# A change to a kernel

A Trainium2 kernel in raw Bass for eight cores. Each change is traced through the code before it is run; then its result is given, and at the end why.

## The inputs

From the reference program:

~~~python
D_MODEL = 2048
BATCH = 1
SEQ = 16384
DEPTH = 1
DEC_BATCH = 4
DEC_SEQ = 2048
PAST_LEN = 128
ATTN_WIDTH = D_MODEL // 2
HEAD_DIM = 64
N_HEADS = ATTN_WIDTH // HEAD_DIM
POOL_WIDTH = D_MODEL - ATTN_WIDTH
POOL_WINDOWS = (2, 4, 8, 16)
N_POOL_GROUPS = len(POOL_WINDOWS)
POOL_GROUP = POOL_WIDTH // N_POOL_GROUPS
DILATED_PATTERNS = ((128, 1), (512, 4), (2048, 16))
D_FF = 4 * D_MODEL
IN_WIDTH = 3 * ATTN_WIDTH + POOL_WIDTH
EPS = 1e-6
NEG = -1e30
kernel_name = "hybrid_dilated_attn_multiscale_pool_encoder"
def setup_inputs(seed: int = 0) -> dict:
    key = jax.random.key(seed)
    ks = jax.random.split(key, 11)
    f32 = jnp.float32
    x_prompt = jax.random.normal(ks[0], (BATCH, SEQ, D_MODEL), f32)
    x_sample = jax.random.normal(ks[1], (DEC_BATCH, DEC_SEQ, D_MODEL), f32)
    ln1_g = 1.0 + 0.02 * jax.random.normal(ks[2], (DEPTH, D_MODEL), f32)
    w_in = jax.random.normal(ks[3], (DEPTH, D_MODEL, IN_WIDTH), f32) * D_MODEL ** -0.5
    pool_w = jax.random.normal(ks[4], (DEPTH, N_POOL_GROUPS, POOL_GROUP, POOL_GROUP), f32) * POOL_GROUP ** -0.5
    pool_scale = 1.0 + 0.1 * jax.random.normal(ks[5], (DEPTH, POOL_WIDTH), f32)
    w_out = jax.random.normal(ks[6], (DEPTH, D_MODEL, D_MODEL), f32) * D_MODEL ** -0.5
    ln2_g = 1.0 + 0.02 * jax.random.normal(ks[7], (DEPTH, D_MODEL), f32)
    w1 = jax.random.normal(ks[8], (DEPTH, D_MODEL, D_FF), f32) * D_MODEL ** -0.5
    w2 = jax.random.normal(ks[9], (DEPTH, D_FF, D_MODEL), f32) * D_FF ** -0.5
    final_g = 1.0 + 0.02 * jax.random.normal(ks[10], (D_MODEL,), f32)
    return {"x_prompt": x_prompt, "x_sample": x_sample, "ln1_g": ln1_g, "w_in": w_in,
            "pool_w": pool_w, "pool_scale": pool_scale, "w_out": w_out, "ln2_g": ln2_g,
            "w1": w1, "w2": w2, "final_g": final_g}
~~~

## The kernel

This version passes the check below. Parts that the changes do not touch are left out, as marked.

~~~python
import contextlib
import numpy as np
import concourse.bass as bass
import concourse.mybir as mybir
from concourse.bass_utils import run_bass_kernel_spmd
F32 = mybir.dt.float32
BF16 = mybir.dt.bfloat16
U8 = mybir.dt.uint8
AF = mybir.ActivationFunctionType
ALU = mybir.AluOpType
D = 2048
DFF = 8192
EPS = 1e-6
NCORES = 8
KB = 1024
# ... lines 16 to 20 left out
NSTEP = 96
NSTEPS = 3 * NSTEP
NPAIR = 24
KINDS = (16, 1, 4)
def step_of(i):
    u, r = divmod(i, NSTEP)
# ... lines 27 to 35 stand in the diff
        done += WEIGHT.get(ev[0], 0)
        while k < len(space) and done * (sum(space) + 1) >= due * total:
            out.append(("AT", first + k))
            k += 1
            due += space[k] if k < len(space) else 0
    assert k == len(space), (first, k)
    return out
def stage_projection():
    evs = [("X", 0, c) for c in range(4)] + [("X", 1, 0), ("X", 1, 1)]
    def keys(s, following):
        for m in range(8):
            evs.extend([("K", s, m, 0), ("K", s, m, 1)])
            if m == 3:
                evs.extend([("S", s), ("R", s)])
            if m % 2 == 1 and following and (s or m in (3, 5)):
                evs.append(("X", s + 1, m // 2 if s else (m + 1) // 2))
    def values(s, following):
        for j in range(4):
            for n in range(2):
                evs.extend([("V", s, j, n, 0), ("V", s, j, n, 1)])
            if following:
                evs.append(("X", s + 1, j))
    def queries(u):
        for m in range(8):
            for half in range(2):
                evs.extend([("Q", u, m, half, 0), ("Q", u, m, half, 1)])
# ... lines 62 to 66 left out
    for s in range(2, 10):
# ... lines 68 to 71 left out
        values(s, own_end)
        if s == 8:
            evs.append(("XH",))
# ... lines 75 to 91 stand in the diff
        for half in range(2):
            a.append(("OP", u, m, half, 0))
            if last:
# ... lines 95 to 100 stand in the diff
        for f in range(32):
            for half in range(2):
                a += [("F1", u, 32 * hf + f, half, 0), ("F1", u, 32 * hf + f, half, 1)]
                if fn and f >= 8 and not hf:
                    a.append(fn.pop(0))
# ... lines 106 to 108 left out
        for m in range(16):
            for half in range(2):
                for p in range(4):
                    a.append(("F2", u, hf, m, half, p))
                    if p == 1 and hf and last:
                        a.append(("SQ2", u) + last)
                last = (m, half)
# ... lines 116 to 139 stand in the diff
    return out, len(p1)
ORDER, P1_LEN = program_order()
SPLIT = {"K": 2, "Q": 2, "V": 2, "U": 2, "OP": 2, "F1": 2, "F2": 4}
ON_ACT = ("V", "S", "R", "SH", "MX", "F1", "S2", "SF")
ON_DVE = ("K", "Q", "UH", "U", "OP", "F2")
def group_of(ev):
    return ev[:-1] if ev[0] in SPLIT else ev
def count_groups():
    no, bk, before, evicted = {}, {}, {}, {}
    turn = {}
    n = {"act": 0, "dve": 0}
    for pos, ev in enumerate(ORDER):
        if ev[0] not in ON_ACT and ev[0] not in ON_DVE:
            continue
        g = group_of(ev)
        if g not in no:
# ... lines 156 to 160 left out
            evicted[g] = (e, n[e])
            turn[bk[g]] = evicted[g]
        if pos < P1_LEN:
            end1 = (len(no), dict(n))
    return no, bk, before, evicted, end1
NO, BANK, BEFORE, EVICTED, END1 = count_groups()
def count_x():
    uses = {}
    for pos, ev in enumerate(ORDER):
        g = group_of(ev)
        if ev[0] in ("OP", "F2", "FN") and g not in uses:
# ... lines 172 to 175 left out
def count_w():
    tiles, first, last = {}, {}, {}
    for pos, ev in enumerate(ORDER):
# ... lines 179 to 190 left out
NWR = 6
# ... lines 192 to 205 left out
    def wait_ge(self, s, v):
        if v > 0 and self.seen.get(s.name, 0) < v:
            self.seen[s.name] = v
            self.e.wait_ge(s, v)
def build_program():
    nc = bass.Bass("TRN2", target_bir_lowering=False)
    def din(name, shape, dt=F32):
        return nc.dram_tensor(name, list(shape), dt, kind="ExternalInput").ap()
# ... lines 214 to 220 left out
    wtab_d = din("wtab", [8, 128, 1536])
    g1_d, g2_d, gf_d = din("g1", [128, 16]), din("g2", [128, 16]), din("gf", [128, 16])
    wq_d, wk_d, wu_d = din("wq", [8, 128, 2048]), din("wk", [8, 128, 2048]), din("wu", [8, 128, 2048])
    wv_d = din("wv", [2, 4, 128, 2048])
# ... lines 225 to 238 left out
    WTB = dsc("WTB", [8, 128, 1536], BF16)
# ... lines 240 to 242 left out
    def view(off, shape, dt):
        n = 1
        for v in shape[1:]:
            n *= v
        nbytes = n * (4 if dt == F32 else 2)
        assert off % 4 == 0 and off + nbytes <= TOP, (off, nbytes)
        ap = arena[:, off:off + nbytes].bitcast(dt)
        if len(shape) == 3:
            ap = ap.rearrange("p (a b) -> p a b", b=shape[2])
        elif len(shape) == 4:
            ap = ap.rearrange("p (a b c) -> p a b c", b=shape[2], c=shape[3])
        return ap
# ... lines 255 to 269 left out
    WQ = view(0, [128, 8, 16, 128], BF16)
# ... lines 271 to 274 left out
    WK = view(64 * KB, [128, 8, 16, 128], BF16)
# ... lines 276 to 281 left out
    WV = view(148 * KB, [128, 2, 16, 512], BF16)
# ... lines 283 to 285 left out
    WU = view(0, [128, 8, 16, 128], BF16)
    hU = [view(32 * KB + 16 * KB * k, [128, 16, 512], BF16) for k in range(3)]
    UTW = 1040
    ut = [view(80 * KB + 4160 * k, [128, UTW], F32) for k in range(2)]
    sa = view(80 * KB + 8320, [128, UTW], F32)
    xh = view(96 * KB, [128, 16, 48], F32)
    sqh = view(99 * KB, [128, 16, 48], F32)
# ... lines 293 to 304 stand in the diff
    tt = [view(130 * KB + 2 * KB * k, [128, 512], F32) for k in range(2)]
    sq = [view(134 * KB + 2 * KB * k, [128, 512], F32) for k in range(2)]
    rl = [view(138 * KB + 2 * KB * k, [128, 512], F32) for k in range(2)]
# ... lines 308 to 318 left out
    pt = [view(o + 2 * KB * k, [128, 1024], BF16) for k in range(NPT)]; o += 2 * KB * NPT
    rc = view(o, [128, 1024], F32); o += 4 * KB
    aost = view(o, [128, 1024], BF16); o += 2 * KB
# ... lines 322 to 328 stand in the diff
    c_wtb = sem("c_wtb")
    wk_ld, wq_ld, wu_ld = sems("wk_ld", 8), sems("wq_ld", 8), sem("wu_ld")
    wv_ld = sems("wv_ld", 2)
    x_ld = sems("x_ld", 2)
    sq_rdy, h_rdy, acc_op = sem("sq_rdy"), sem("h_rdy"), sem("acc_op")
    dn = sem("dn")
# ... lines 335 to 346 left out
    uh_cp, pl_d, pl_p = sem("uh_cp"), sem("pl_d"), sem("pl_p")
    mx_st = sems("mx_st", 2)
# ... lines 349 to 355 left out
    w_ld = sems("w_ld", NWR)
# ... lines 357 to 363 left out
    def evicted(q, g):
        e, n = EVICTED[g]
        q.wait_ge(ev_act if e == "act" else ev_dve, n)
    def end_of_projection(q):
        q.wait_ge(dn, END1[0])
        q.wait_ge(ev_act, END1[1]["act"])
        q.wait_ge(ev_dve, END1[1]["dve"])
    def free_h(s):
        if s in (2, 4):
            return NO["Q", s // 2, 7, 1] + 1
        return NO["V", s, 3, 1] + 1
# ... lines 375 to 389 left out
    for g in NO:
# ... lines 391 to 398 left out
    for g in XUSE:
        if g[0] == "OP" and g[2] > 0:
            nas += 1
            SQNO[g] = len(SQFREE)
            SQFREE.append((0, nas))
        elif g[0] == "F2" and g[2] == 1 and g[3] > 0:
            naf += 1
            SQNO[g] = len(SQFREE)
            SQFREE.append((1, naf))
    def sq_free(q, n):
        if n >= 2:
            which, count = SQFREE[n - 2]
# ... lines 411 to 417 stand in the diff
    def score_ops(i):
        u, hp, st, d, part = step_of(i)
        K, Q = kt[hp % 2], qt[hp % 2]
        Q16 = Q.rearrange("p h (c i) -> p h c i", i=64)
        ops = []
        if d == 1:
            for v in (2 * part, 2 * part + 1):
                S = bank(v % 2).rearrange("p (h c i) -> p h c i", h=2, i=16)
                if v == 0:
                    ops.append((K[:, 960 + 1024:960 + 1152], Q16[:, :, :, 56:64], S[:, :, :, 0:8]))
                    ops.append((K[:, 960:960 + 128], Q16[:, :, :, 0:8], S[:, :, :, 8:16]))
                else:
                    ops.append((K[:, 960 + 128 * v:960 + 128 * v + 128], Q16[:, :, :, 8 * (v - 1):8 * (v + 1)], S))
        elif d == 4:
            c = part
            Qr = Q[:, :, (c % 2) * 512:(c % 2) * 512 + 512].rearrange("p h (r w i) -> p w h r i", w=2, i=64)[:, c // 2]
            def keys(k):
                b = 768 + 512 * k + c
                return K[:, b:b + 509:4]
            S = bank(0).rearrange("p (h r i) -> p h r i", h=2, i=64)
            ops.append((keys(2), Qr[:, :, :, 32:64], S[:, :, :, 0:32]))
            ops.append((keys(0), Qr[:, :, :, 0:32], S[:, :, :, 32:64]))
            ops.append((keys(1), Qr, bank(1).rearrange("p (h r i) -> p h r i", h=2, i=64)))
        else:
            for ci in range(4):
                c = 2 * part + ci % 2 + 8 * (ci // 2)
                q0 = (c % 2) * 512 + (c // 2) * 64
                ops.append((K[:, c:c + 2033:16], Q[:, :, q0:q0 + 64],
                            bank(0)[:, 128 * ci:128 * ci + 128].rearrange("p (h i) -> p h i", h=2)))
            for c2 in range(2):
                c = 2 * part + c2
                two = Q16.rearrange("p h (b a c) i -> p h b a c i", b=2, a=2)[:, :, c2, :, part, :]
                ops.append((K[:, 2048 + c:2048 + c + 1017:8], two,
                            bank(1)[:, 256 * c2:256 * c2 + 256].rearrange("p (h a i) -> p h a i", h=2, a=2)))
        return ops
    def value_ops(i):
# ... lines 454 to 456 left out
        for hl in range(2):
            vc = slice(128 * hl, 128 * hl + 128)
            if d == 1:
                for v in (2 * part, 2 * part + 1):
                    for c2 in range(2):
                        at = 512 * (v % 2) + 256 * hl + 128 * c2
                        pv = P[:, at:at + 128]
# ... lines 464 to 478 left out
            else:
# ... lines 480 to 483 left out
                for c2 in range(2):
                    at = 512 + 256 * c2 + 128 * hl
# ... lines 486 to 489 left out
    def pe_program(e):
        q = Engine(e)
        def products(i):
# ... lines 493 to 502 left out
            for v, p, hl, c2, out in value_ops(i):
                if st == 0 and n:
                    q.wait_ge(o_rdy, 2 * (n - 1) + hl + 1)
                ins = e.matmul(out, lhsT=v, rhs=p, start=(st == 0 and (hl, c2) not in begun), stop=True,
                               skip_group_check=True)
                begun.add((hl, c2))
            ins.then_inc(pv_done, 1)
        def score(i):
# ... lines 511 to 518 left out
            for keys, queries, out in score_ops(i):
                ins = e.matmul(out, lhsT=keys, rhs=queries, start=True, stop=True, skip_group_check=True)
            ins.then_inc(sc_full, 1)
# ... lines 522 to 527 left out
        for ev in ORDER:
# ... lines 529 to 542 left out
            ins = None
            if kind == "K":
                s, m = ev[1:3]
                q.wait_ge(wk_ld[m], 16)
                for kc in range(8 * part, 8 * part + 8):
                    if kc % 4 == 0:
                        q.wait_ge(h_rdy, 4 * s + kc // 4 + 1)
                    ins = e.matmul(out, lhsT=WK[:, m, kc, :], rhs=hh_p[s % 2][:, kc, :],
                                   start=(kc == 0), stop=(kc == 15))
            elif kind == "Q":
                u, m, half = ev[1:4]
                q.wait_ge(wq_ld[m], 16)
                for kc in range(8 * part, 8 * part + 8):
                    ins = e.matmul(out, lhsT=WQ[:, m, kc, :], rhs=hh_p[half][:, kc, :],
                                   start=(kc == 0), stop=(kc == 15))
            elif kind == "V":
                s, j, n = ev[1:4]
                q.wait_ge(wv_ld[n], 64)
                for kc in range(8 * part, 8 * part + 8):
                    ins = e.matmul(out, lhsT=hh_p[s % 2][:, kc, 128 * j:128 * j + 128], rhs=WV[:, n, kc, :],
                                   start=(kc == 0), stop=(kc == 15))
            elif kind == "S":
                q.wait_ge(acc_op, 8 * (ev[1] + 1))
                ins = e.matmul(out, lhsT=ones_f[:], rhs=acc, start=True, stop=True)
            elif kind == "R":
                for j in range(4):
                    ins = e.matmul(out[:, j:j + 1], lhsT=acc[:, 128 * j:128 * j + 128],
                                   rhs=ones_f[:, 0:1], start=True, stop=True)
            elif kind == "SH":
                q.wait_ge(acch_op, 4)
                ins = e.matmul(out[:, 0:48], lhsT=ones_f[:], rhs=acch, start=True, stop=True)
            elif kind == "UH":
# ... lines 575 to 577 left out
                for kc in range(16):
                    ins = e.matmul(out[:, 0:48], lhsT=WU[:, m, kc, :], rhs=hh[:, kc, :],
                                   start=(kc == 0), stop=(kc == 15))
            elif kind == "U":
# ... lines 582 to 584 left out
                for kc in range(8 * part, 8 * part + 8):
                    ins = e.matmul(out, lhsT=WU[:, m, kc, :], rhs=hU[t % 3][:, kc, :],
                                   start=(kc == 0), stop=(kc == 15))
            elif kind == "MX":
                G, dtl, half = ev[1:4]
                q.wait_ge(pw_ld, 16)
                q.wait_ge(pl_p, 2 * G + 2)
                for cc in range(2):
                    ins = e.matmul(out, lhsT=pw[:, G % 4, cc, 128 * dtl:128 * dtl + 128],
                                   rhs=pooled[(2 * G + cc) % 4][:, 512 * half:512 * half + 512],
                                   start=(cc == 0), stop=(cc == 1))
            elif kind == "OP":
                u, m, half = ev[1:4]
                t = WNO["WO", u, m]
                q.wait_ge(w_ld[t % NWR], 16 * (t // NWR + 1))
                order = list(range(8, 16)) + list(range(8))
# ... lines 601 to 607 stand in the diff
                t = WNO["W1", u, f]
                q.wait_ge(w_ld[t % NWR], 16 * (t // NWR + 1))
                for kc in range(8 * part, 8 * part + 8):
# ... lines 611 to 617 stand in the diff
                q.wait_ge(as_op, 30 * (u + 1))
                ins = e.matmul(out, lhsT=ones_f[:], rhs=accs[half], start=True, stop=True)
            elif kind == "F2":
# ... lines 621 to 623 left out
                q.wait_ge(w_ld[t % NWR], 16 * (t // NWR + 1))
                for k in range(8 * part, 8 * part + 8):
                    if m == 0:
                        q.wait_ge(a_rdy, F1NO["F1", u, 32 * hf + k, half] + 1)
                    ins = e.matmul(out, lhsT=wr[t % NWR][:, k % 16, :], rhs=aT(u, k, half),
                                   start=(k == 0), stop=(k == 31))
            elif kind == "SF":
                u, half = ev[1:3]
                q.wait_ge(af_op, 30 * (u + 1))
                ins = e.matmul(out, lhsT=ones_f[:], rhs=accf[half], start=True, stop=True)
            if part == SPLIT.get(kind, 1) - 1:
                ins.then_inc(dn, 1)
    def act_program(e):
# ... lines 637 to 648 left out
        for ev in ORDER:
# ... lines 650 to 653 left out
            if kind == "X":
                n = 4 * ev[1] + ev[2]
                q.wait_ge(x_ld[n % 2], 16 * (n // 2 + 1))
                for k in range(2):
                    t = 2 * n + k
                    if t >= 2:
                        q.wait_ge(acc_op, sums_of(t - 2))
# ... lines 661 to 674 left out
            elif kind == "S":
                q.wait_ge(dn, NO[g] + 1)
                e.activation(out=lnrow, in_=bank(BANK[g]), func=AF.Ln, scale=1.0 / D,
                             bias=epsc[0:128, 0:1]).then_inc(ev_act, 1)
            elif kind == "R":
                s = ev[1]
                q.wait_ge(dn, NO[g] + 1)
                e.activation(out=lnr, in_=bank(BANK[g])[:, 0:4], func=AF.Ln, scale=1.0 / D,
                             bias=epsc[0:128, 0:1]).then_inc(ev_act, 1)
                evicted(q, ("S", s))
                if s >= 2:
                    evicted(q, ("Q", s // 2 - 1, 7, 1) if s - 2 < 6 else ("K", s - 2, 7))
# ... lines 687 to 689 left out
                evicted(q, g)
                e.activation(out=rv[:, 4 * s:4 * s + 4], in_=lnr, func=AF.Exp, scale=-0.5).then_inc(rv_rdy, 1)
            elif kind == "V":
                s, j, n = ev[1:4]
                vt = 4 * s + j
                q.wait_ge(dn, NO[g] + 1)
# ... lines 696 to 701 left out
                e.activation(out=vst[vt % 2][:, 8 * n:8 * n + 8, 0:64],
                             in_=bank(BANK[g]).rearrange("p (a b) -> p a b", b=64), func=AF.Copy,
                             scale=rv[:, vt:vt + 1]).then_inc(ev_act, 1)
            elif kind == "SH":
                q.wait_ge(dn, NO[g] + 1)
                e.activation(out=acch, in_=bank(BANK[g])[:, 0:48], func=AF.Ln, scale=1.0 / D,
                             bias=epsc[0:128, 0:1]).then_inc(ev_act, 1)
                evicted(q, g)
                e.activation(out=rh, in_=acch, func=AF.Exp, scale=-0.5).then_inc(rh_rdy, 1)
            elif kind == "MX":
                G, dtl, half = ev[1:4]
                mo = 2 * G + dtl
                q.wait_ge(dn, NO[g] + 1)
                if half == 0:
                    end_of_projection(q)
                    q.wait_ge(c_ld[3], 16)
                    q.wait_ge(mx_st[mo % 2], 16 * (mo // 2))
                e.activation(out=mxs[mo % 2][:, 512 * half:512 * half + 512], in_=bank(BANK[g]), func=AF.Copy,
                             scale=psc[:, mo % 8:mo % 8 + 1]).then_inc(ev_act, 1)
            elif kind == "SQ1":
# ... lines 722 to 724 left out
                evicted(q, g)
                if m == 0:
                    q.wait_ge(c_ld[1], 16)
                    if u:
                        evicted(q, ("F2", u - 1, 1, 15, 1))
# ... lines 730 to 741 stand in the diff
                u, m, half = ev[1:4]
                g = ("F2", u, 1, m, half)
                x = xk(m, half) if u == 2 else xb[XUSE[g] % NXB]
# ... lines 745 to 753 left out
                    e.dma_start(out=X2D[u, m, half], in_=x).then_inc(xb_st[XUSE[g] % NXB], 16)
            elif kind == "F1":
                n = F1NO[g]
# ... lines 757 to 762 stand in the diff
                buf = accs[half] if kind == "S2" else accf[half]
                q.wait_ge(dn, NO[g] + 1)
                e.activation(out=buf, in_=bank(BANK[g]), func=AF.Ln, scale=1.0 / D,
                             bias=epsc[0:128, 0:1]).then_inc(ev_act, 1)
                evicted(q, g)
# ... lines 768 to 771 left out
    def dve_program(e):
        q = Engine(e)
        adds = 0
# ... lines 775 to 785 left out
        for ev in ORDER:
# ... lines 787 to 790 left out
            if kind == "X":
# ... lines 792 to 794 left out
                if s >= 2:
                    q.wait_ge(dn, free_h(s - 2))
                    if s < 8:
                        q.wait_ge(hb_st[s % 2], 16 * (s // 2))
                for k in range(4):
                    ins = e.tensor_scalar(out=hh_p[s % 2][:, 4 * c + k, :], in0=xc[n % 2][:, k, :],
                                          scalar1=g1[:, 4 * c + k:4 * c + k + 1], scalar2=None, op0=ALU.mult)
                ins.then_inc(h_rdy, 1)
                for k in range(2):
                    t = 2 * n + k
                    q.wait_ge(sq_rdy, t + 1)
                    if t % 8:
                        q.wait_ge(acc_op, sums_of(t) - 1)
                        e.tensor_tensor(out=accw, in0=sqx[0] if t % 8 == 1 else accw, in1=sqx[k],
                                        op=ALU.add).then_inc(acc_op, 1)
                if c == 3:
                    q.wait_ge(acc_op, 8 * s + 7)
                    if s:
                        q.wait_ge(dn, NO["R", s - 1] + 1)
                    e.tensor_tensor(out=acc, in0=accw[:, 0, :], in1=accw[:, 1, :], op=ALU.add).then_inc(acc_op, 1)
            elif kind == "K":
                s, m = ev[1:3]
                q.wait_ge(dn, NO[g] + 1)
# ... lines 818 to 830 left out
            elif kind == "Q":
                u, m, half = ev[1:4]
                n = 8 * u + m
                q.wait_ge(dn, NO[g] + 1)
# ... lines 835 to 851 left out
            elif kind == "V":
# ... lines 853 to 855 left out
                if copies:
                    evicted(q, g)
# ... lines 858 to 867 left out
            elif kind == "XH":
                q.wait_ge(xh_ld, 16)
                for kc in range(16):
                    ins = e.tensor_scalar(out=hh[:, kc, :], in0=xh[:, kc, :], scalar1=g1[:, kc:kc + 1],
                                          scalar2=None, op0=ALU.mult)
                ins.then_inc(hh_rdy, 1)
            elif kind == "UH":
                q.wait_ge(dn, NO[g] + 1)
                q.wait_ge(rh_rdy, 1)
                e.tensor_tensor(out=uh[:, ev[1], :], in0=bank(BANK[g])[:, 0:48], in1=rh,
                                op=ALU.mult).then_inc(ev_dve, 1)
            elif kind == "U":
                u, m, half = ev[1:4]
                n = 8 * u + m
                t = ut[n % 2]
                q.wait_ge(dn, NO[g] + 1)
                q.wait_ge(ru_ld[u % 2], 16 * (u // 2 + 1))
                if half == 0 and n >= 2:
                    q.wait_ge(pl_p, n - 1)
                e.tensor_tensor(out=t[:, 8 + 512 * half:520 + 512 * half], in0=bank(BANK[g]), in1=rrU[u % 2][:, half, :],
                                op=ALU.mult).then_inc(ev_dve, 1)
                if half == 0:
# ... lines 890 to 910 stand in the diff
                        adds += 1
                    q.wait_ge(pl_d, adds)
                    if n >= 4:
                        q.wait_ge(dn, NO["MX", (n - 4) // 2, 1, 1] + 1)
                    e.scalar_tensor_tensor(out=pooled[n % 4], in0=mean, scalar=1.0 / w, in1=t[:, 8:1032],
                                           op0=ALU.mult, op1=ALU.subtract).then_inc(pl_p, 1)
# ... lines 917 to 934 left out
            elif kind == "OP":
                k = XUSE[g]
                q.wait_ge(dn, NO[g] + 1)
                q.wait_ge(xb_ld[k % NXB], 16 * (k // NXB + 1))
                e.tensor_tensor(out=xb[k % NXB], in0=bank(BANK[g]), in1=xb[k % NXB], op=ALU.add).then_inc(ev_dve, 1)
            elif kind == "F2":
                u, hf, m, half = ev[1:5]
                n = F2NO[g]
                q.wait_ge(dn, NO[g] + 1)
# ... lines 944 to 963 left out
    def pool_program(e):
        q = Engine(e)
        tiles = 0
        def weight_tile(t):
            if t >= NWR:
                q.wait_ge(dn, WLAST[t - NWR])
            key = WLIST[t]
            if key[0] == "WO":
                src = wo_d[key[2]]
            elif key[0] == "W1":
                src = w1_d[key[2]]
            else:
                src = w2_d[key[2], key[3], key[4]]
            e.dma_start(out=wr[t % NWR], in_=src.rearrange("p (a b) -> p a b", b=128)).then_inc(w_ld[t % NWR], 16)
        def add_keys(n):
# ... lines 979 to 983 left out
            e.dma_start(out=KT[2 * k:2 * k + 2, :, r:r + 512].rearrange("m p r -> p m r"), in_=kdup[n % 2],
                        accum_op=ALU.add).then_inc(ka_st[n % 2], 16)
        def add_values(vt):
# ... lines 987 to 991 left out
            r = ROW_L3 + 512 * (s - 6) + 128 * j
            e.dma_start(out=VA[r:r + 128, :], in_=vdup[n % 2], accum_op=ALU.add).then_inc(va_st, 16)
        e.memset(ones_f[:], 1.0).then_inc(c_one, 1)
# ... lines 995 to 1000 stand in the diff
            g = group_of(ev)
            whole = kind not in SPLIT or ev[-1] == SPLIT[kind] - 1
            if kind == "X" and ev[1:] == (1, 3):
# ... lines 1004 to 1016 stand in the diff
                    add_values(4 * s - 1)
            elif kind == "V" and ev[3:] == (0, 0):
                s, j = ev[1:3]
# ... lines 1020 to 1024 left out
                if s in (6, 7):
                    m = 4 * (s - 6) + j
                    q.wait_ge(dn, NO["Q", 2, 7, 1] + 1)
                    e.dma_start(out=WU[:, m], in_=wu_d[m].rearrange("p (a b) -> p a b", b=128)).then_inc(wu_ld, 16)
            elif kind == "XH":
                q.wait_ge(sqh_rdy, 1)
                for k, w in enumerate((8, 4, 2, 1)):
                    q.wait_ge(acch_op, k)
                    o = acch.unsqueeze(1) if w == 1 else sqh[:, 0:w, :]
                    e.tensor_tensor(out=o, in0=sqh[:, 0:w, :], in1=sqh[:, w:2 * w, :], op=ALU.add).then_inc(acch_op, 1)
                q.wait_ge(acc_op, 80)
# ... lines 1036 to 1040 left out
            elif kind == "UH" and ev[1] == 7:
                evicted(q, g)
                for t in range(NWR):
                    weight_tile(t)
                tiles = NWR
            elif kind == "SQ1" and ev[2] > 0:
# ... lines 1047 to 1051 left out
                e.tensor_tensor(out=accs[half], in0=accs[half], in1=sq[SQNO[g] % 2], op=ALU.add).then_inc(as_op, 1)
            elif kind == "SQ2" and ev[2] > 0:
# ... lines 1054 to 1057 left out
                e.tensor_tensor(out=accf[half], in0=accf[half], in1=sq[SQNO["F2", u, 1, m, half] % 2],
                                op=ALU.add).then_inc(af_op, 1)
            elif kind == "F1" and whole:
                u, f, half = ev[1:4]
                n = F1NO[g]
                evicted(q, g)
                if f == 0 and half == 0:
                    q.wait_ge(dn, NO["U", 2, 7, 1] + 1)
                if f % 32 == 0 and (u or f):
                    before = ("F2", u, 0, 15, 1) if f else ("F2", u - 1, 1, 15, 1)
                    q.wait_ge(dn, NO[before] + 1)
                if f % 32 == 16:
                    q.wait_ge(dn, NO["OP", u, 15, 1] + 1)
                e.tensor_tensor(out=aT(u, f, half), in0=rl[n % 2], in1=rl[n % 2], op=ALU.mult).then_inc(a_rdy, 1)
            elif kind == "F2" and whole:
                u, hf, m, half = ev[1:5]
                k, n = XUSE[g], F2NO[g]
                evicted(q, g)
                q.wait_ge(xb_ld[k % NXB], 16 * (k // NXB + 1))
                o = xb[k % NXB]
                if u == 2 and hf == 1:
# ... lines 1079 to 1081 left out
                    q.wait_ge(dn, NO["F1", 2, 63, 1] + 1)
                e.tensor_tensor(out=o, in0=xb[k % NXB], in1=tt[n % 2], op=ALU.add).then_inc(xa_rdy, 1)
            while whole and g in NO and tiles >= NWR and tiles < len(WLIST) and WLAST[tiles - NWR] <= NO[g] + 1:
                weight_tile(tiles)
                tiles += 1
    def sp_program(e):
        q = Engine(e)
        def x_chunk(n):
# ... lines 1090 to 1095 stand in the diff
            evicted(q, ("K", s, 7))
            rows = [HOME[SEQ[s] // 2] + 512 * (s % 2)]
            if s in (4, 5):
                rows.append(ROW_R2 + 512 * (s % 2))
# ... lines 1100 to 1106 left out
        def store_values(vt):
            s, j = vt // 4, vt % 4
            evicted(q, ("V", s, j, 1))
# ... lines 1110 to 1119 left out
        def store_queries(n):
            q.wait_ge(ev_dve, EVICTED["Q", n // 8, n % 8, 1][1])
            e.dma_start(out=QT[n // 8, n % 8], in_=qst[n % 4]).then_inc(q_st[n % 4], 16)
        def load_h(t):
            if t >= 3:
                q.wait_ge(dn, NO["U", (t - 3) // 2, 7, (t - 3) % 2] + 1)
            q.wait_ge(hb_st[t % 2], 16 * 3)
            e.dma_start(out=hU[t % 3], in_=HB[t].rearrange("p (a b) -> p a b", b=512)).then_inc(hu_ld[t % 3], 16)
        def load_rows(u):
            if u == 2:
                evicted(q, ("U", 0, 7, 1))
            q.wait_ge(rr_st[0], 16 * 3)
            q.wait_ge(rr_st[1], 16 * 3)
            e.dma_start(out=rrU[u % 2], in_=RRD[2 * u:2 * u + 2].rearrange("a p t -> p a t")).then_inc(ru_ld[u % 2], 16)
        def store_mixed(mo):
            evicted(q, ("MX", mo // 2, mo % 2, 1))
            e.dma_start(out=CAT[mo // 8, 8 + mo % 8], in_=mxs[mo % 2]).then_inc(mx_st[mo % 2], 16)
        def load_pair(n):
            u, hp = divmod(n, 8)
# ... lines 1139 to 1147 left out
            e.dma_start(out=wt[n % 2], in_=WTB[hp]).then_inc(wt_ld[n % 2], 16)
        def load_v1(n, part):
            u, hp = divmod(n, 8)
# ... lines 1151 to 1158 left out
        def load_v4(n, part):
            u, hp = divmod(n, 8)
# ... lines 1161 to 1166 left out
        def load_v16(n, part):
            u, hp = divmod(n, 8)
# ... lines 1169 to 1180 left out
        def store_heads(n):
            q.wait_ge(o_rdy, 2 * n + 2)
            e.dma_start(out=CAT[n // 8, n % 8], in_=aost).then_inc(ao_st, 16)
# ... lines 1184 to 1191 stand in the diff
            else:
# ... lines 1193 to 1199 stand in the diff
                return
            g = XLIST[k]
            if k >= NXB:
# ... lines 1203 to 1211 left out
            if g[0] == "OP":
                u, m, half = g[1:4]
                src = xt_d[2 * u + half][:, m, :]
            elif g[0] == "F2":
# ... lines 1216 to 1218 left out
                src = X1D[u, m, half]
            else:
# ... lines 1221 to 1223 left out
                src = X2D[u, m, half]
            e.dma_start(out=xb[k % NXB], in_=src).then_inc(xb_ld[k % NXB], 16)
# ... lines 1226 to 1244 left out
        values = queries = mixed = heads = 0
        for ev in ORDER:
# ... lines 1247 to 1252 left out
            elif kind == "K" and ev[3] == 0:
# ... lines 1254 to 1256 left out
                elif m == 1:
                    while values < 4 * s:
                        store_values(values)
                        values += 1
                if m == 1:
                    if s < 6:
                        q.wait_ge(h_rdy, 4 * s + 4)
# ... lines 1264 to 1269 left out
            elif kind == "Q" and ev[4] == 0:
# ... lines 1271 to 1275 left out
                while half and queries < 8 * u + m:
                    store_queries(queries)
                    queries += 1
            elif kind == "V" and ev[4] == 1 and ev[3] == 0:
                s, j = ev[1:3]
                if j == 0:
# ... lines 1282 to 1285 left out
                    elif s:
                        while queries < 8 * (s // 2 + 1):
                            store_queries(queries)
                            queries += 1
                while values < 4 * s + j:
                    store_values(values)
                    values += 1
                if s == 9 and j == 1:
# ... lines 1294 to 1299 left out
                    q.wait_ge(h_rdy, 40)
                    q.wait_ge(sq_rdy, 80)
                    load_h(1)
# ... lines 1303 to 1308 stand in the diff
                q.wait_ge(dn, NO["V", 8, 3, 1] + 1)
                e.dma_start(out=xh, in_=xh_d).then_inc(xh_ld, 16)
            elif kind == "SH":
                while values < 40:
# ... lines 1313 to 1315 left out
                e.dma_start(out=edge, in_=edge_d).then_inc(ed_ld, 16)
# ... lines 1317 to 1322 left out
                q.wait_ge(c_wtb, 16)
# ... lines 1324 to 1332 left out
            elif kind == "U" and ev[4] == 1:
# ... lines 1334 to 1341 left out
                    elif half == 0:
                        load_h(5)
            elif kind == "MX" and ev[3] == 1:
# ... lines 1345 to 1353 stand in the diff
                i = ev[1]
                n, st = divmod(i - 2, 12)
                if n >= 0:
                    if st >= 1:
                        p, k = divmod(st - 1, 3)
# ... lines 1359 to 1368 left out
                        load_v4(n, 3)
                    if st == 0 and n and n + 1 < NPAIR:
                        load_pair(n + 1)
# ... lines 1372 to 1381 stand in the diff
                if m == 1:
                    for quarter in (2, 3, 0):
                        load_cat(u + 1, quarter)
                elif m == 13:
                    while heads < 8 * u + 16:
                        store_heads(heads)
                        heads += 1
                    load_cat(u + 1, 1)
# ... lines 1390 to 1419 left out
def _wtab():
# ... lines 1421 to 1423 left out
    for h in range(16):
        hl, out = h % 2, w[h // 2]
        for d, n, col in ((1, 16, 0), (4, 4, 512)):
            wide = 256 // n
            for c in range(n):
                cls = 2 * (c % 8) + c // 8 if n == 16 else c
                j = (n * np.arange(wide // 2) + cls)[None, :].astype(np.float64)
# ... lines 1431 to 1455 left out
def kernel(x_prompt, x_sample, ln1_g, w_in, pool_w, pool_scale, w_out, ln2_g, w1, w2, final_g):
# ... lines 1457 to 1480 left out
    for c in range(NCORES):
# ... lines 1482 to 1497 left out
        edge = np.zeros((128, 12, 16), dtype=np.float32)
# ... lines 1499 to 1506 left out
        in_maps.append(dict(common, xt=xt, xh=xh, vx=vx, mab=mab, edge=edge))
# ... lines 1508 to 1520 left out
~~~

## The check

Each version is built for the chip and then run in the instruction-level simulator with its race detector on. The run must end, and the outputs must be finite and agree with the reference within bounds. A version can fail by a data race, a semaphore race, a deadlock, NaN or inf, wrong values, a read of memory that it has not written, or a refusal by the build. The simulator fills memory that was never written with NaN and refuses most reads of bytes that still belong to an earlier tile.

## Change 1, to the kernel above

~~~diff
--- before.py
+++ after.py
@@ -27,9 +27,9 @@
     hp, st = divmod(r, 12)
     return u, hp, st, KINDS[st % 3], st // 3
 WEIGHT = {"K": 8, "Q": 8, "V": 8, "U": 8, "OP": 8, "F1": 8, "F2": 8, "MX": 2, "UH": 2, "S2": 2, "SF": 2}
-def spread(dense, first, end):
+def spread(dense, first, end, rest):
     total = sum(WEIGHT.get(ev[0], 0) for ev in dense)
-    space = [2 if k % 12 == 2 else 1 for k in range(first, end)]
+    space = [rest if k % 12 == 2 else 1 for k in range(first, end)]
     out, k, done, due = [], 0, 0, 1
     for ev in dense:
         out.append(ev)
@@ -75,17 +75,27 @@
     evs.append(("SH",))
     return evs
 def stage_pooling():
-    evs = [("UH", m) for m in range(8)]
+    evs, pool = [("UH", m) for m in range(8)], []
     for G in range(12):
         u, g = divmod(G, 4)
         tiles = [(0, 0), (1, 0), (0, 1), (1, 1)] if u and not g else [(0, 0), (0, 1), (1, 0), (1, 1)]
         for n, (mm, half) in enumerate(tiles):
-            evs += [("U", u, 2 * g + mm, half, 0), ("U", u, 2 * g + mm, half, 1)]
-            if n == 0 and G >= 2:
-                evs.append(("MX", G - 2, 1, 1))
-            elif n and G:
-                evs.append(("MX", G - 1, (n - 1) // 2, (n - 1) % 2))
-    return evs
+            while pool and pool[0][1] <= 2 * G + mm - 2:
+                evs.append(pool.pop(0))
+            for p in range(2):
+                evs.append(("U", u, 2 * g + mm, half, p))
+                if pool:
+                    evs.append(pool.pop(0))
+            mixing = ("MX", G - 2, 1, n) if n < 2 else ("MX", G - 1, 0, n - 2)
+            if mixing[1] >= 0:
+                while any(po[1] <= 2 * mixing[1] + 1 for po in pool):
+                    evs.append(pool.pop(0))
+                evs.append(mixing)
+            if pool:
+                evs.append(pool.pop(0))
+            if half:
+                pool += [("PO", 2 * G + mm, lvl) for lvl in range(g + 2)]
+    return evs, pool
 def stage_unit(u):
     a, last = [], None
     for m in range(16):
@@ -95,6 +105,8 @@
                 a.append(("SQ1", u) + last)
             a.append(("OP", u, m, half, 1))
             last = (m, half)
+            if u == 0 and m in (2, 3):
+                a.append(("MX", 11, m - 2, half))
     a.append(("SQ1", u) + last)
     fn = [("FN", u - 1, m, half) for m in range(16) for half in range(2)] if u else []
     for hf in range(2):
@@ -116,24 +128,24 @@
         if hf:
             a += [("SQ2", u) + last, ("SF", u, 0), ("SF", u, 1)]
     return a
-PRE = 10
+PRE = 3
 def program_order():
     p1 = stage_projection()
-    pb = stage_pooling()
-    out = p1 + pb[:16] + spread(pb[16:], 0, NSTEP)
+    pb, pool = stage_pooling()
+    out = p1 + pb[:16] + spread(pb[16:], 0, NSTEP, 4)
     at = NSTEP
     for k in range(PRE):
         out.append(("AT", at + k))
-        if k == 0:
-            out.append(("MX", 10, 1, 1))
-        if k == 5:
-            out += [("MX", 11, dtl, half) for dtl in range(2) for half in range(2)]
+        if k < 2:
+            out.append(("MX", 10, 1, k))
+        out += pool[2 * k:2 * k + 2]
+    out += pool[2 * PRE:]
     at += PRE
     for u in range(3):
         d = stage_unit(u)
         end = min((u + 2) * NSTEP + 2, NSTEPS + 2)
         if end > at:
-            out += spread(d[:-50], at, end) + d[-50:]
+            out += spread(d[:-50], at, end, 2) + d[-50:]
             at = end
         else:
             out += d
@@ -293,12 +305,12 @@
     hh = view(102 * KB, [128, 16, 48], BF16)
     acch = view(104 * KB, [128, 48], F32)
     rh = view(104 * KB + 256, [128, 48], F32)
-    edge = view(120 * KB, [128, 12, 16], F32)
-    pooled = [view(122 * KB + 2 * KB * k, [128, 1024], BF16) for k in range(4)]
+    edge = view(95 * KB, [128, 12, 16], F32)
+    pooled = [view((122, 124, 146, 148)[k] * KB, [128, 1024], BF16) for k in range(4)]
     pw = view(130 * KB, [128, 4, 2, 256], BF16)
-    mxs = [view(134 * KB + 2 * KB * k, [128, 1024], BF16) for k in range(2)]
-    rrU = [view(138 * KB + 4 * KB * k, [128, 2, 512], F32) for k in range(2)]
-    uh = view(146 * KB, [128, 8, 48], F32)
+    mxs = [view(138 * KB + 2 * KB * k, [128, 1024], BF16) for k in range(2)]
+    rrU = [view((134, 142)[k] * KB, [128, 2, 512], F32) for k in range(2)]
+    uh = view(93 * KB, [128, 8, 48], F32)
     R = [view(32 * KB * k, [128, 16, 1024], BF16) for k in range(3)]
     wr = [view(96 * KB + 4 * KB * k, [128, 16, 128], BF16) for k in range(NWR)]
     xb = [view(120 * KB + 2 * KB * k, [128, 512], F32) for k in range(NXB)]
@@ -322,7 +334,7 @@
     assert o <= TOP, o
     def xk(m, half):
         n = 2 * m + half
-        base = 32 * KB * ((2 + 1) % 3) if n < 16 else 150 * KB
+        base = 32 * KB * ((2 + 2) % 3) if n < 16 else 150 * KB
         return view(base + 2 * KB * (n % 16), [128, 512], F32)
     c_ld = sems("c_ld", 6)
     c_one = sem("c_one")
@@ -411,7 +423,7 @@
             q.wait_ge(af_op if which else as_op, count)
     def aT(u, f, half):
         f %= 32
-        reg = R[(u + 2) % 3] if f < 16 else R[u % 3]
+        reg = R[u % 3] if f < 16 else R[(u + 1) % 3]
         return reg[:, f % 16, 512 * half:512 * half + 512]
     def acc_bank(hl, c2):
         return bank(2 + 2 * hl + c2)
@@ -601,7 +613,7 @@
                 for k in range(8 * part, 8 * part + 8):
                     kc = order[k]
                     q.wait_ge(cat_ld[kc // 4], 16 * (u + 1))
-                    ins = e.matmul(out, lhsT=wr[t % NWR][:, kc, :], rhs=R[u % 3][:, kc, 512 * half:512 * half + 512],
+                    ins = e.matmul(out, lhsT=wr[t % NWR][:, kc, :], rhs=R[(u + 1) % 3][:, (kc + 8) % 16, 512 * half:512 * half + 512],
                                    start=(k == 0), stop=(k == 15))
             elif kind == "F1":
                 u, f, half = ev[1:4]
@@ -611,7 +623,7 @@
                     if f == 0:
                         q.wait_ge(h2_rdy, OPNO["OP", u, kc, half] + 1)
                     ins = e.matmul(out, lhsT=wr[t % NWR][:, kc, :],
-                                   rhs=R[(u + 1) % 3][:, kc, 512 * half:512 * half + 512],
+                                   rhs=R[(u + 2) % 3][:, kc, 512 * half:512 * half + 512],
                                    start=(kc == 0), stop=(kc == 15))
             elif kind == "S2":
                 u, half = ev[1:3]
@@ -730,12 +742,11 @@
                     e.activation(out=accs[half], in_=x, func=AF.Square).then_inc(s2_rdy, 1)
                 else:
                     n = SQNO[g]
-                    if n < 2:
-                        q.wait_ge(mx_st[0], 16 * 12)
-                        q.wait_ge(mx_st[1], 16 * 12)
                     sq_free(q, n)
                     e.activation(out=sq[n % 2], in_=x, func=AF.Square).then_inc(s2_rdy, 1)
-                e.activation(out=R[(u + 1) % 3][:, m, 512 * half:512 * half + 512], in_=x, func=AF.Copy,
+                if u == 0 and m == 8:
+                    q.wait_ge(pl_p, 24)
+                e.activation(out=R[(u + 2) % 3][:, m, 512 * half:512 * half + 512], in_=x, func=AF.Copy,
                              scale=g2[:, m:m + 1]).then_inc(h2_rdy, 1)
                 e.dma_start(out=X1D[u, m, half], in_=x).then_inc(xb_st[XUSE[g] % NXB], 16)
             elif kind == "SQ2":
@@ -757,6 +768,9 @@
                 q.wait_ge(dn, NO[g] + 1)
                 if n >= 2:
                     q.wait_ge(a_rdy, n - 1)
+                else:
+                    q.wait_ge(mx_st[0], 16 * 12)
+                    q.wait_ge(mx_st[1], 16 * 12)
                 e.activation(out=rl[n % 2], in_=bank(BANK[g]), func=AF.Relu).then_inc(ev_act, 1)
             elif kind in ("S2", "SF"):
                 u, half = ev[1:3]
@@ -890,21 +904,24 @@
                     evicted(q, ("UH", m))
                     e.tensor_copy(out=t[:, 0:8], in_=uh[:, m, 16 * u:16 * u + 8]).then_inc(uh_cp, 1)
                     e.tensor_copy(out=t[:, 1032:1040], in_=uh[:, m, 16 * u + 8:16 * u + 16]).then_inc(uh_cp, 1)
+            elif kind == "PO":
+                n, lvl = ev[1:3]
+                u, m = divmod(n, 8)
+                t, G, w = ut[n % 2], n // 2, 2 << (m // 2)
+                if lvl == 0:
+                    q.wait_ge(uh_cp, 2 * n + 2)
+                    evicted(q, ("U", u, m, 1))
+                    q.wait_ge(pl_p, n)
                 else:
-                    G, w = n // 2, 2 << (m // 2)
-                    q.wait_ge(uh_cp, 2 * n + 2)
-                    evicted(q, g)
-                    q.wait_ge(pl_p, n)
-                    for lvl in range(m // 2 + 1):
-                        src = sa if lvl else t
-                        wide = UTW + 1 - (2 << lvl)
-                        if lvl:
-                            q.wait_ge(pl_d, adds)
-                        e.tensor_tensor(out=sa[:, 0:wide], in0=src[:, 0:wide], in1=src[:, 1 << lvl:wide + (1 << lvl)],
-                                        op=ALU.add).then_inc(pl_d, 1)
-                        adds += 1
+                    q.wait_ge(pl_d, adds)
+                if lvl <= m // 2:
+                    src = sa if lvl else t
+                    wide = UTW + 1 - (2 << lvl)
+                    e.tensor_tensor(out=sa[:, 0:wide], in0=src[:, 0:wide], in1=src[:, 1 << lvl:wide + (1 << lvl)],
+                                    op=ALU.add).then_inc(pl_d, 1)
+                    adds += 1
+                else:
                     q.wait_ge(ed_ld, 16)
-                    q.wait_ge(pl_d, adds)
                     mean = sa[:, 8 - w // 2:1032 - w // 2]
                     for k, cols in enumerate((mean[:, 0:8], mean[:, 1016:1024])):
                         e.tensor_tensor(out=cols, in0=cols, in1=edge[:, G, 8 * k:8 * k + 8], op=ALU.mult).then_inc(pl_d, 1)
@@ -995,6 +1012,8 @@
         e.memset(ones_b[:], 1.0).then_inc(c_one, 1)
         e.memset(epsc[:], EPS).then_inc(c_one, 1)
         for m in range(8):
+            if m == 2:
+                q.wait_ge(h_rdy, 3)
             e.dma_start(out=WK[:, m], in_=wk_d[m].rearrange("p (a b) -> p a b", b=128)).then_inc(wk_ld[m], 16)
         for ev in ORDER:
             kind = ev[0]
@@ -1004,13 +1023,16 @@
                 q.wait_ge(h_rdy, 8)
                 for m in range(8):
                     e.dma_start(out=WQ[:, m], in_=wq_d[m].rearrange("p (a b) -> p a b", b=128)).then_inc(wq_ld[m], 16)
-                for n in range(2):
-                    for ch in range(4):
-                        e.dma_start(out=WV[:, n, 4 * ch:4 * ch + 4, :],
-                                    in_=wv_d[n, ch].rearrange("p (a b) -> p a b", b=512)).then_inc(wv_ld[n], 16)
-                e.dma_start(out=WTB, in_=wtab_d).then_inc(c_wtb, 16)
+            elif kind == "Q" and ev[1] == 0 and ev[3:] == (0, 0):
+                m = ev[2]
+                n, ch = divmod(m, 4)
+                q.wait_ge(dn, NO["K", 1, 7] + 1 + 2 * m)
+                e.dma_start(out=WV[:, n, 4 * ch:4 * ch + 4, :],
+                            in_=wv_d[n, ch].rearrange("p (a b) -> p a b", b=512)).then_inc(wv_ld[n], 16)
             elif kind == "K" and ev[3] == 0:
                 s, m = ev[1:3]
+                if s == 2 and m == 0:
+                    e.dma_start(out=WTB, in_=wtab_d).then_inc(c_wtb, 16)
                 if s in (6, 7) and m >= 5:
                     add_keys(4 * (s - 4) + m - 5)
                 if s in (7, 8) and m == 1:
@@ -1090,6 +1112,8 @@
             if n >= 2:
                 q.wait_ge(h_rdy, n - 1)
                 q.wait_ge(sq_rdy, 2 * (n - 1))
+            if n == 4:
+                q.wait_ge(wk_ld[4], 16)
             c = n % 4
             e.dma_start(out=xc[n % 2], in_=xt_d[n // 4][:, 4 * c:4 * c + 4, :]).then_inc(x_ld[n % 2], 16)
         def store_keys(s):
@@ -1184,8 +1208,10 @@
         def load_cat(u, quarter):
             if u:
                 q.wait_ge(dn, NO["F1", u - 1, 63, 1] + 1)
+            elif quarter < 2:
+                q.wait_ge(dn, NO["U", 2, 7, 0] + 1)
             else:
-                q.wait_ge(dn, NO["U", 2, 7, 1] + 1)
+                q.wait_ge(dn, NO["U", 1, 7, 0] + 1)
             if quarter < 2:
                 n = 8 * u + 4 * quarter + 3
                 q.wait_ge(ao_st, 16 * (n + 1))
@@ -1193,7 +1219,7 @@
                 for k in range(2):
                     q.wait_ge(mx_st[k], 16 * (4 * u + 2 * (quarter - 1)))
             c = 4 * quarter
-            e.dma_start(out=R[u % 3][:, c:c + 4, :],
+            e.dma_start(out=R[(u + 1) % 3][:, (c + 8) % 16:(c + 8) % 16 + 4, :],
                         in_=CAT[u, c:c + 4].rearrange("m p t -> p m t")).then_inc(cat_ld[quarter], 16)
         def load_x(k):
             if k >= len(XLIST):
@@ -1303,6 +1329,7 @@
                     q.wait_ge(dn, NO["K", 9, 7] + 1)
                     load_h(2)
                     evicted(q, ("K", 9, 7))
+                    q.wait_ge(acc_op, 80)
                     load_rows(0)
                     load_rows(1)
             elif kind == "XH":
@@ -1345,9 +1372,8 @@
                 while mixed < 2 * ev[1] + ev[2] + 1:
                     store_mixed(mixed)
                     mixed += 1
-                if mixed == 24:
-                    q.wait_ge(pl_p, 24)
-                    q.wait_ge(dn, NO["MX", 11, 1, 1] + 1)
+                if mixed == 22:
+                    q.wait_ge(dn, NO["MX", 10, 1, 1] + 1)
                     for k in range(3):
                         load_x(k)
             elif kind == "AT":
@@ -1372,10 +1398,15 @@
                     if st == 2 and heads < n:
                         store_heads(heads)
                         heads += 1
-                if i == NSTEP + 3:
-                    for quarter in (2, 3, 0):
-                        load_cat(0, quarter)
-                if i == NSTEP + 5:
+                if i == NSTEP - 12:
+                    load_cat(0, 2)
+                    load_cat(0, 3)
+                if i == NSTEP + 1:
+                    load_cat(0, 0)
+                if i == NSTEP + 2:
+                    while heads < 8:
+                        store_heads(heads)
+                        heads += 1
                     load_cat(0, 1)
             elif kind == "F2" and ev[5] == 0 and ev[2] == 1 and ev[1] < 2 and ev[4] == 0:
                 u, m = ev[1], ev[3]
~~~

### Trace

1. The diff, hunk by hunk.
- `spread` gains `rest`, the slot cost at `k % 12 == 2`.
- `stage_pooling` emits `("PO", n, lvl)` events and returns the leftovers. MX lags further.
- `stage_unit(0)` holds MX 11 after OP m=2,3. `PRE` goes from 10 to 3.
- `edge`, `pooled`, `mxs`, `rrU` and `uh` move, and so does the `xk` base.
- The R roles rotate: cat in R[u+1], h2 in R[u+2], aT in R[u] then R[u+1]. The cat halves are swapped by `(kc + 8) % 16`.
- The `mx_st` waits move from SQ1 to F1. SQ1 at u=0, m=8 waits `pl_p` 24.
- The DVE pooling is cut into PO levels.
- WK loads wait `h_rdy` 3, WV loads are paced by Q, WTB moves to K(2,0), and x chunk 4 waits `wk_ld[4]`.
- `load_cat` gets new waits and triggers, `load_rows` an `acc_op` wait, and `load_x` starts at mixed 22.

2. Start-up. Can Pool at `q.wait_ge(h_rdy, 3)` and SP at `wk_ld[4]` block each other? Chunks 0 to 3 come before chunk 4 on SP, and DVE and ACT process them without WK. So `h_rdy` reaches 3, Pool issues WK[2..7], and chunk 4 goes. No cycle.

3. WV. Pool at Q(0,m) waits `NO["K",1,7] + 1 + 2 * m`, which is Q m-1 done if Q follows K directly. `free_h(0)` returns a V group although Q(0) reads `hh_p[0]`, so Q(0) precedes V(0); the emitting lines are left out. Q needs only `wq_ld`, issued at X(1,3). m=0..7 gives n=0,1 with four chunks each, 64 per semaphore, as V waits. WTB is a casting DMA from the Pool queue, which the Trainium skill's DMA page allows there.

4. PO ordering. Take G=0: tiles (0,0),(0,1), then PO 0 is appended (g=0: levels 0,1). At G, mm the loop first pops every PO up to 2G+mm-2, so U n never precedes PO n-2 on DVE, and its wait `pl_p >= n-1` is reachable. The final PO level of n waits MX((n-4)//2,1,1), that is MX(G-2,1,1), emitted at tile 1 of G. PO 2G is appended after that mixing, and in the reordered case only at tile 2. Before MX(G-1,0,·), every PO up to 2G-1 is popped, so PE's `pl_p >= 2G+2` is met. The last G leaves POs 22 and 23: any remainder is emitted in PRE by `pool[2*k:2*k+2]` and `pool[2*PRE:]`, ahead of MX 11. No cycle there.

5. PO data. Level 0 waits both halo copies, `evicted(U half 1)` and `pl_p >= n`, which frees `sa`. Later levels wait `pl_d >= adds`. The mean level (`lvl == m//2+1`, since g+2 levels exist) waits `pl_d` before the edge multiplies and again before the write of `pooled`. The read-after-write on the same engine, for which the Trainium skill's Vector page wants a semaphore, is covered each time.

6. New addresses. `uh` takes 93 to 94.5 KB and `edge` 95 to 95.75 KB, above `sa`, which ends at 80 KB + 12480 B = 92.2 KB. Both lie in WK[7] (92 to 96 KB). The `edge` load follows SP's own wait on K(9,7), and UH's `dn` value is later still. Closed. `rrU[0]` at 134 KB is loaded after K(9,7), `sq_rdy` 80 and now `acc_op` 80; the phase-1 occupant is declared in left-out lines, so no more can be said.

7. `pooled`: n%4 = 0,1 at 122, 124 KB, and 2,3 at 146, 148 KB. WV at 148 KB was last read by V, earlier in PE order than the U that DVE waits on. `load_x(0..2)` covers 120 to 126 KB and waits MX(10,1,1). MX 10 uses pooled 20%4 and 21%4, so 122 and 124 are free, while MX 11 uses 146 and 148. Does SQ1 m=0 write `accs` over them before MX 11? The declaration of `accs` is left out; nothing printed places it there.

8. `mxs` at 138 KB shares with `rl`. F1 n=0 waits both `mx_st` at 192: 24 stores, 12 per semaphore, the last issued at MX(11,1,1) in OP m=3, before F1. `sq` at 134 KB now shares with `rrU[0]`, last read by U(2,7,1); SQ1's `evicted(OP)` is a later `ev_dve` count. The removed wait is thus replaced.

9. `load_cat(0,2)` and `(0,3)` write R[1] rows 0..7, 32 to 48 KB, which is `hU[0]`. Its last reader is t=3, U(1,7,1), yet the wait names U(1,7,0). Is U(1,7,1) still reading? The trigger is AT 84. Total weight is 768 - 48 + 84 = 804, the space sum 120. The due of AT 84 is 1 + 84 + 21 = 106, so 106·804/121 = 704 is done; 100 remains, 72 of it G=11, so AT 84 falls in G=10 after MX(8,1,1). SP has already waited that MX's eviction, which follows G=7's U(1,7,1) in PE order. The Trainium skill says matmuls start and complete in program order. Closed through `dn`, ACT and `ev_act`.

10. Quarters 0 and 1 write 48 to 64 KB, `hU[1]`, last read at t=4, U(2,7,0), the one named. Quarter 1 at AT 98 stores head pair 7 first. Its last step 95 is multiplied at AT 97, as `divmod(i - 2, 12)` and the end `NSTEPS + 2` show. OP follows AT 98, so the load is issued before PE waits `cat_ld[1]`. The DVE lines that raise `o_rdy` are left out, but the final AT, 289, handles step 287 under the same lag.

11. R rotation. u=0: cat R1, h2 R2, aT R0 then R1. h2 rows 8..15 (80 to 96 KB) cover `ut`, `sa`, `uh`, `edge`; `pl_p` 24 at m=8 closes that. Rows 0..7 cover `hU[2]`, done before OP. aT f<16 overwrites WU after U(2,7,1); f=16 waits OP(15,1). u=1: cat R2 after F1(0,63,1), h2 R0 after F2(0,1,15,1), aT R1, R2. u=2: cat R0, h2 R1, aT R2, R0; `xk` in R1 waits F1(2,63,1). The swap agrees: chunk c lands at (c+8)%16 and OP reads `(kc + 8) % 16`.

12. `spread` keeps its assert: at the end done = total and due never exceeds the space sum + 1. PO has weight 0 and no entry in NO.

13. The riskiest access is the early cat load over `hU[0]` with the weak wait; the stores of MX up to G=8 on the same SP queue close it. The remaining doubt is hidden placements near 134 and 146 KB. The forecast is a pass.

Verdict before the run: it passes the check (chance of passing: 73 in 100).

### Result

The version passed the check.

## Why change 1 passed

A near version deadlocked:

~~~text
DeadlockException: Deadlock detected!
simulate(): machine quiescent with 5 timeline(s) still parked — deadlock:
  Core 0: DVE waits for an instruction of its own.
  Core 0: DVE is stuck at I-29636 (EventSemaphore, just before kernel.py:899): pl_p (Sem173) is 7 and must be >= 8. DVE I-29646 (TensorScalarPtr, kernel.py:930) would add 1, but comes 10 instructions after this wait, on the same engine; 16 more instructions would add to it.
[cut]
~~~

From that version to this one:

~~~diff
--- before.py
+++ after.py
@@ -81,18 +81,19 @@
         tiles = [(0, 0), (1, 0), (0, 1), (1, 1)] if u and not g else [(0, 0), (0, 1), (1, 0), (1, 1)]
         for n, (mm, half) in enumerate(tiles):
+            while pool and pool[0][1] <= 2 * G + mm - 2:
+                evs.append(pool.pop(0))
             for p in range(2):
                 evs.append(("U", u, 2 * g + mm, half, p))
                 if pool:
                     evs.append(pool.pop(0))
+            mixing = ("MX", G - 2, 1, n) if n < 2 else ("MX", G - 1, 0, n - 2)
+            if mixing[1] >= 0:
+                while any(po[1] <= 2 * mixing[1] + 1 for po in pool):
+                    evs.append(pool.pop(0))
+                evs.append(mixing)
+            if pool:
+                evs.append(pool.pop(0))
             if half:
                 pool += [("PO", 2 * G + mm, lvl) for lvl in range(g + 2)]
-            if n == 0 and G >= 2:
-                evs.append(("MX", G - 2, 1, 1))
-            elif n and G:
-                evs.append(("MX", G - 1, (n - 1) // 2, (n - 1) % 2))
-            if pool and n:
-                evs.append(pool.pop(0))
-            if len(pool) > 6:
-                evs.append(pool.pop(0))
     return evs, pool
 def stage_unit(u):
@@ -136,7 +137,8 @@
     for k in range(PRE):
         out.append(("AT", at + k))
-        if k == 0:
-            out.append(("MX", 10, 1, 1))
-    out += pool
+        if k < 2:
+            out.append(("MX", 10, 1, k))
+        out += pool[2 * k:2 * k + 2]
+    out += pool[2 * PRE:]
     at += PRE
     for u in range(3):
@@ -1403,4 +1405,7 @@
                     load_cat(0, 0)
                 if i == NSTEP + 2:
+                    while heads < 8:
+                        store_heads(heads)
+                        heads += 1
                     load_cat(0, 1)
             elif kind == "F2" and ev[5] == 0 and ev[2] == 1 and ev[1] < 2 and ev[4] == 0:
~~~

DVE runs its program in order, so a wait there on a semaphore that only DVE raises, such as `pl_p`, must have its increments earlier in DVE's own program, which follows `ORDER`. For each half-0 tile, U n≥2 waits `q.wait_ge(pl_p, n - 1)`: PO 0 to PO n-2 must be finished. This rule comes from the code.

The line that keeps it right is `while pool and pool[0][1] <= 2 * G + mm - 2:`, run before each tile.

The first weak place is G=4, whose tiles (like those of G=8) are reordered to (0,0),(1,0),(0,1),(1,1): U 9 comes second and needs `pl_p` 8, hence PO 7. PO 7 has five levels, appended after G=3's last tile. The near version, which lacks that loop, pops level 0 there, levels 1 and 2 during tile (0,0), level 3 after U 9's first part, and level 4 only after the second. Level 4 is the `scalar_tensor_tensor` that raises `pl_p`.

That fits the message: `pl_p` is 7, must be >= 8, and the TensorScalarPtr comes 10 instructions later on the same engine; 7 + 1 + 16 = 24 in all. The passing version empties PO 7 before the tile's matmuls.

On a chip. No chip run of this version is shown, and a pass in the simulator leaves that open.

The trace in hindsight. The forecast was right. Step 4 tested U n against PO n-2, the fault that the near version's message reports.

False in step 4: "leaves POs 22 and 23"; PO 22 is popped out within G=11, so only PO 23's five levels remain. Also "`pl_p >= 2G+2` is met": for MX(G-1,0,·) the wait is 2G.

False in step 9: "704 is done; 100 remains". 704·121 = 85,184 is below 106·804 = 85,224, so AT 84 comes at 712, with 92 left. It still follows MX(8,1,1), at 696.

Steps 3, 6, 7 and 10 rest partly on left-out lines: Q before V, the occupant at 134 KB, the place of `accs`, the `o_rdy` increments. The pass settles these for the checker only.

To carry over. When work is split into pieces and deferred on an in-order engine, check for each wait there that the last piece raising its semaphore is emitted earlier, especially where the tile order is permuted.
